# A change to a kernel

A Trainium2 kernel in raw Bass. Each change is traced through the code before it is run; then its result is given, and at the end why.

## The inputs

From the reference program:

~~~python
D_MODEL = 1024
BATCH = 1
SEQ = 1024
DEPTH = 2
N_HEADS = 8
HEAD_DIM = 64
ATT_WIDTH = N_HEADS * HEAD_DIM
POOL_GROUPS = 4
POOL_WIDTH = D_MODEL - ATT_WIDTH
POOL_GROUP_DIM = POOL_WIDTH // POOL_GROUPS
POOL_WINDOWS = (2, 4, 8, 16)
MIX_WIDTH = ATT_WIDTH + POOL_WIDTH
IN_WIDTH = 3 * ATT_WIDTH + POOL_WIDTH
DILATED_BRANCHES = ((128, 1), (512, 4), (2048, 16))
ROT_DIM = HEAD_DIM // 4
ROPE_THETA = 500000.0
N_EXPERT_GROUPS = 4
EXPERTS_PER_GROUP = 4
N_EXPERTS = N_EXPERT_GROUPS * EXPERTS_PER_GROUP
TOP_K_IN_GROUP = 2
D_EXPERT = D_MODEL // 4
RMS_EPS = 1e-6
NEG_INF = -1e30
kernel_name = "hybrid_dilated_attn_pool_hiermoe"
_drawn_inputs = setup_inputs
def setup_inputs(seed: int = 0) -> dict:
    key = jax.random.key(seed)
    ks = jax.random.split(key, 16)
    f32 = jnp.float32
    nrm = lambda k, shape: jax.random.normal(k, shape, dtype=f32)
    return {
        "x": nrm(ks[0], (BATCH, SEQ, D_MODEL)),
        "norm1_gain": 1.0 + 0.02 * nrm(ks[1], (DEPTH, D_MODEL)),
        "w_in": nrm(ks[2], (DEPTH, D_MODEL, IN_WIDTH)) * D_MODEL ** -0.5,
        "q_norm_gain": 1.0 + 0.02 * nrm(ks[3], (DEPTH, HEAD_DIM)),
        "k_norm_gain": 1.0 + 0.02 * nrm(ks[4], (DEPTH, HEAD_DIM)),
        "w_pool": nrm(ks[5], (DEPTH, POOL_GROUPS, POOL_GROUP_DIM, POOL_GROUP_DIM)) * POOL_GROUP_DIM ** -0.5,
        "pool_scale": 1.0 + 0.02 * nrm(ks[6], (DEPTH, POOL_WIDTH)),
        "w_out": nrm(ks[7], (DEPTH, MIX_WIDTH, D_MODEL)) * MIX_WIDTH ** -0.5,
        "norm2_gain": 1.0 + 0.02 * nrm(ks[8], (DEPTH, D_MODEL)),
        "w_group": nrm(ks[9], (DEPTH, D_MODEL, N_EXPERT_GROUPS)) * D_MODEL ** -0.5,
        "b_group": 0.01 * nrm(ks[10], (DEPTH, N_EXPERT_GROUPS)),
        "w_router": nrm(ks[11], (DEPTH, D_MODEL, N_EXPERTS)) * D_MODEL ** -0.5,
        "b_router": 0.01 * nrm(ks[12], (DEPTH, N_EXPERTS)),
        "w_gate": nrm(ks[13], (DEPTH, N_EXPERTS, D_MODEL, D_EXPERT)) * D_MODEL ** -0.5,
        "w_up": nrm(ks[14], (DEPTH, N_EXPERTS, D_MODEL, D_EXPERT)) * D_MODEL ** -0.5,
        "w_down": nrm(ks[15], (DEPTH, N_EXPERTS, D_EXPERT, D_MODEL)) * D_EXPERT ** -0.5,
    }
def setup_inputs(seed=0):
    import zlib
    import numpy as np
    out = dict(_drawn_inputs(seed))
    spreads = {}
    factors = {'q_norm_gain': 6.743, 'k_norm_gain': 8.0, 'b_group': 2.873, 'b_router': 4.261}
    for name, (base, spread) in spreads.items():
        noise = np.random.default_rng([zlib.crc32(name.encode()), seed]).standard_normal(out[name].shape)
        drawn = base * np.exp(spread * noise) if base else spread * noise
        out[name] = __import__('jax').numpy.asarray(drawn.astype(out[name].dtype))
    for name, factor in factors.items():
        out[name] = (out[name] * factor).astype(out[name].dtype)
    return out
~~~

## The kernel

This version passes the check below. Parts that the changes do not touch are left out, as marked.

~~~python
import math
from contextlib import ExitStack
import numpy as np
import concourse.bass as bass
from concourse import mybir
P = 128
DEPTH, SEQ, D = 2, 1024, 1024
HEADS, HD = 8, 64
ATT = HEADS * HD
NG, GD = 4, 128
POOL_WINDOWS = (2, 4, 8, 16)
BRANCHES = ((128, 1), (512, 4), (2048, 16))
ROT, THETA = HD // 4, 500000.0
EG, EPG = 4, 4
NE, FE = EG * EPG, 256
EPS = 1e-6
NEG = -1e30
T = SEQ // P
K = D // P
PAIRS = HEADS // 2
BLOCKS = (2 * SEQ - NE) // P + NE
ROWS = BLOCKS * P
NR = EG + NE
C_MASK, C_ID, C_LOW, C_ONE = 0, SEQ, SEQ + P, SEQ + 2 * P
C_COS = C_ONE + P
C_SIN = C_COS + T * ROT
C_JJ = C_SIN + T * ROT
C_TOK = C_JJ + P
C_DESC = C_TOK + 2 * T
C_THR = C_DESC + 4
# ... lines 31 to 37 stand in the diff
BIAS_R = GQK + 2 * HD
NPAR = BIAS_R + NR
RING = 3
# ... lines 41 to 44 left out
def shape_constants():
    c = np.zeros((P, C_ALL), np.float32)
    row = np.arange(P)[:, None]
    dist = (T - 1) * P + row - np.arange(SEQ)[None, :]
    count = np.zeros(dist.shape, np.int64)
# ... lines 50 to 58 left out
    both = np.concatenate([cos, cos], 1), np.concatenate([-sin, sin], 1)
    for at, table in zip((C_COS, C_SIN), both):
        c[:, at:at + T * ROT] = table.reshape(T, P, ROT).transpose(1, 0, 2).reshape(P, T * ROT)
    c[:, C_JJ:C_JJ + P] = np.arange(P)
    c[:, C_TOK:C_TOK + 2 * T] = np.tile(P * np.arange(T), 2)[None, :] + row + 1
    c[:, C_DESC:C_DESC + 4] = 4 - np.arange(4)
    c[:, C_THR:C_THR + T] = np.where(np.arange(T) > 0, P * np.arange(T), -1)
    e = np.arange(NE)
# ... lines 67 to 72 stand in the diff
    f16 = mybir.dt.float16
    f32, i32, bf16, f32r = mybir.dt.float32, mybir.dt.int32, mybir.dt.bfloat16, mybir.dt.float32r
    ALU, ACT, AX = mybir.AluOpType, mybir.ActivationFunctionType, mybir.AxisListType
    ds = bass.ds
    ctx = ExitStack()
    with ctx:
        def sb(name, shape, dt=f32):
            return ctx.enter_context(nc.sbuf_tensor(name, shape, dt))
        def sem(name):
            return ctx.enter_context(nc.semaphore(name))
# ... lines 83 to 86 left out
        PAD = 16
# ... lines 88 to 90 left out
        AT_Q = AT_K + 4 * SEQ
        big_start = -(-nc.sbuf_base // 32) * 32
        big = sb("big", [P, AT_Q + 4 * SEQ])
# ... lines 94 to 102 left out
        A = sb("arena", [P, 8192])
        cst = sb("cst", [P, C_ALL])
# ... lines 105 to 108 left out
        wpool = sb("wpool", [P, NG, GD])
        st = sb("st", [P, 160])
        gate_w = sb("gate_w", [P, 2, T])
# ... lines 112 to 114 left out
        ps = ctx.enter_context(nc.psum_tensor("ps", [P, 8, 512], f32))
# ... lines 116 to 135 left out
        AT_E, E_GU, E_ALL = AT_V // 2, K * 2 * FE, K * 2 * FE + 2 * D
# ... lines 137 to 141 left out
        def ring(at, size, n=2, inner=None):
# ... lines 143 to 156 left out
        att = kT_r.rearrange("p (a t c) -> p a t c", a=PAIRS, c=P)
        prT = ring(2048, SEQ, inner=P)
# ... lines 159 to 168 stand in the diff
        HALF_GU = K * 2 * FE // 2
        gu_hi = [part(f"gu_hi{i}", at, HALF_GU) for i, at in enumerate((0, 2 * HALF_GU, AT_A))]
        gu_lo = [part(f"gu_lo{i}", at + HALF_GU, HALF_GU) for i, at in enumerate((0, 2 * HALF_GU, AT_A))]
        gain2_row = A[:, 0:D]
        experts = big[:, :]
        def raw_gu(e, h):
            return experts[:, ds(((e + 2) % SLOTS) * E_ALL + AT_E + h * HALF_GU, HALF_GU)]
# ... lines 176 to 179 left out
        low = cst[:, C_LOW:C_LOW + P]
        ones = cst[:, C_ONE:C_ONE + P]
        desc = cst[:, C_DESC:C_DESC + 4]
# ... lines 183 to 218 left out
        poolT_ready = sem("poolT_ready")
        wo_split = sem("wo_split")
        cat_top = sem("cat_top")
        cat_ready = sem("cat_ready")
        op_done = sem("op_done")
        x_upd = sem("x_upd")
        sd2 = sem("sd2")
        xs2_ready = sem("xs2_ready")
        xt2_done = sem("xt2_done")
        h2T_ready = sem("h2T_ready")
        rt_done = sem("rt_done")
        logits = sem("logits")
        ge_ready = sem("ge_ready")
# ... lines 232 to 239 stand in the diff
        routed = sem("routed")
        gate_parts = sem("gate_parts")
        gates_listed = sem("gates_listed")
# ... lines 243 to 247 left out
        xtm_done = sem("xtm_done")
# ... lines 249 to 252 left out
        gu_half = sem("gu_half")
        gu_done = sem("gu_done")
        silu_done = sem("silu_done")
        a_ready = sem("a_ready")
        a_t_done = sem("a_t_done")
        aT_ready = sem("aT_ready")
        dn_done = sem("dn_done")
# ... lines 260 to 263 left out
        s_passed = sem("s_passed")
        def upto(l, per_layer, n):
            return l * per_layer + n + BIAS
# ... lines 267 to 288 left out
            def link(self, ins):
                ins.then_inc(self.s, 1)
                self.n += 1
                self.eng.wait_ge(self.s, self.n)
# ... lines 293 to 295 left out
        def steps(eng, n, body, chain=None, ring=2):
            body(0, 0, 0)
            loops = (n - 2) // ring
            with eng.Fori(0, loops) as j:
                if chain:
                    chain.restart()
                for i in range(1, ring + 1):
                    body(ring * j + i, i % ring, j + i // ring)
            if chain:
                chain.restart()
            for t in range(1 + ring * loops, n):
                body(t, t % ring, t // ring)
# ... lines 308 to 330 left out
        def turns_to(n):
            return n + 1 if n < T else max(T, n - 1)
        def kept(n):
            return n in (T, T + 1)
        SURE = (2 * SEQ // P - 1) // RING
        SPARE = BLOCKS - 2 * SEQ // P
        def before(slot, m):
            return (slot - 1) % RING, m - 1 if slot == 0 else m
        def after(slot, m):
            return (slot + 1) % RING, m + 1 if slot == RING - 1 else m
        def first(t):
            return isinstance(t, int) and t == 0
        def near_end(t, n):
            return isinstance(t, int) and t >= n - 2
        def last(t, n):
            return isinstance(t, int) and t == n - 1
# ... lines 347 to 367 stand in the diff
        block = ctx.enter_context(nc.Block())
        @block.sync
        def _(sp):
# ... lines 371 to 390 left out
            with sp.Fori(0, DEPTH) as l:
                wout = w_out[ds(l, 1), :, :].rearrange("a (k p) n -> p (a k) n", p=P)
                with sp.If(l > 0):
# ... lines 394 to 414 left out
                    sp.sem_inc(s_passed, 1)
                    for t in range(2 + RING, T):
                        sp.dma_start(xr[:, t, :], out[t * P:(t + 1) * P, :]).then_inc(s_again[t], 16)
                    for t in range(2 + RING, T):
# ... lines 419 to 424 stand in the diff
                sp.wait_ge(x_ready, upto(l, T, T))
# ... lines 426 to 596 left out
        def _(a_):
# ... lines 598 to 634 left out
            with a_.Fori(0, DEPTH) as l:
# ... lines 636 to 738 left out
                def store_tokens(t, par_):
                    a_.wait_ge(xs2_ready, upto(l, T, t + 1))
                    a_.dma_start(token_rows[ds(t * P, P), :], xs2[par_]).then_inc(s_tok[par_], 16)
                    a_.dma_start(out[ds(t * P, P), :], xr[:, t, :]).then_inc(s_base, 16)
                def cat_high(t, par_):
                    if not first(t):
                        a_.wait_ge(op_done, upto(l, T, t - 1))
                    sc.activation(cat_hi[par_][:, 0:4, :], attT[:, :, ds(t * P, P)], ACT.Copy)
                    sc.activation(cat_hi[par_][:, 4:8, :], poolT[:, :, ds(t * P, P)], ACT.Copy).then_inc(cat_top, 1)
                a_.wait_ge(at_ev, upto(l, 2 * PAIRS, 2 * PAIRS))
                a_.wait_ge(pv_done, upto(l, 16 * PAIRS, 16 * PAIRS))
                a_.wait_ge(poolT_ready, upto(l, 2 * NG, 2 * NG))
                cat_high(0, 0)
                def out_act(t, par_, m):
# ... lines 753 to 769 stand in the diff
                    return a_.value_load(block_e[0:1, ds(t, 1)], min_val=0, max_val=NE - 1)
                def rows_high(t):
                    a_.wait_ge(xtm_done, upto(l, BLOCKS, t + 1))
                    sc.activation(xgT_hi, ps[:, 0:2, :].rearrange("p a (k n) -> p (a k) n", n=P), ACT.Copy)\
                        .then_inc(xg_top, 1)
                def moe_down(t, slot, m):
                    a_.wait_ge(dn_done, upto(l, BLOCKS, t + 1))
# ... lines 777 to 817 left out
                def maybe_act(t, slot, m):
                    with a_.If(used > t):
                        moe_act(t, slot, m)
                    with a_.Else():
# ... lines 822 to 824 left out
                        if not last(t, BLOCKS):
                            a_.sem_inc(gu_top, 1 if near_end(t, BLOCKS) else 2)
                            a_.sem_inc(xg_top, 1)
# ... lines 828 to 833 stand in the diff
                e1 = expert_of(1)
                for i in range(2):
                    a_.wait_ge(s_tok[i], (l + 1) * (16 * (T // 2)) + 1)
                    a_.sem_inc(s_passed, 1)
                a_.wait_ge(s_base, (l + 1) * (16 * T))
                a_.sem_inc(s_passed, 1)
                rows_high(0)
                raw = raw_gu(e1, 0)
                a_.wait_ge(gu_loaded, upto(l, NE, e1 + 1))
# ... lines 843 to 863 left out
        def _(dve):
# ... lines 865 to 871 stand in the diff
            def rsqrt(ss, sd, r, tmp, scale):
                ch.link(ve.tensor_scalar(tmp, ss, scale, EPS, ALU.mult, ALU.add))
                ch.link(ve.reciprocal(r, sd))
# ... lines 875 to 878 left out
            def times_gain(dst, gain, banks, waited):
                for h in range(2):
                    ins = ve.tensor_tensor(out=dst[:, 4 * h:4 * h + 4, :],
# ... lines 882 to 971 left out
            with dve.Fori(0, DEPTH) as l:
# ... lines 973 to 1043 left out
                for n in range(2 * NG):
                    g, h = n // 2, n % 2
                    dve.wait_ge(pm_done, upto(l, 2 * NG, n + 1))
                    ve.tensor_scalar(poolT[:, g, 512 * h:512 * h + 512], ps[:, n % 4, :],
                                         par[:, PSC + g:PSC + g + 1], None, ALU.mult).then_inc(poolT_ready, 1)
                ch.restart()
                def add_bias(t, par_):
                    dve.wait_ge(rt_done, upto(l, T, t + 1))
                    ve.scalar_tensor_tensor(out=R("lg", NR)[:, ds(t, 1), :],
                                            in0=ps[:, 6 + par_, 0:NR].unsqueeze(1),
                                            scalar=st[:, 8 + par_:9 + par_] if last(t, T) else 1.0,
                                            in1=par[:, BIAS_R:BIAS_R + NR].unsqueeze(1), op0=ALU.mult,
                                            op1=ALU.add).then_inc(logits, 1)
                def gain2(t, par_):
                    dve.wait_ge(xt2_done, upto(l, T, t + 1))
                    if last(t, T):
                        times_gain(h2T[par_], par[:, G2:G2 + K], 4, h2T_ready)
                    else:
                        ve.tensor_copy(h2T[par_], ps[:, 4:6, :].rearrange("p a (k n) -> p (a k) n", n=P)).then_inc(h2T_ready, 1)
                def cat_low(t, par_):
                    dve.wait_ge(cat_top, upto(l, T, t + 1))
                    for c, src in ((0, attT), (4, poolT)):
                        ins = ve.tensor_tensor(out=cat_lo[par_][:, c:c + 4, :], in0=src[:, :, ds(t * P, P)],
                                               in1=cat_hi[par_][:, c:c + 4, :].bitcast(f32), op=ALU.subtract)
# ... lines 1068 to 1169 stand in the diff
                                        op0=ALU.add, op1=ALU.add).then_inc(rows_known, 1)
                ch.link(ve.tensor_copy(start_i[:, 0:NE], R("start")))
                ch.link(ve.tensor_tensor(out=start_i[:, NE:NE + 1], in0=R("start")[:, NE - 1:NE],
                                         in1=R("te")[:, NE - 1:NE], op=ALU.add))
                big = R("tmp3").rearrange("p (j e) -> p j e", e=NE)
                tt(big, cst[:, C_JJ:C_JJ + 32].unsqueeze(2).to_broadcast([P, 32, NE]),
                   R("start").unsqueeze(1).to_broadcast([P, 32, NE]), ALU.is_ge)
# ... lines 1177 to 1183 stand in the diff
                                                op0=ALU.add, op1=ALU.add))
                def gu_low(raw, t, slot, h):
                    dve.wait_ge(gu_top, upto(l, 2 * BLOCKS, 2 * t + h + 1))
                    i = (2 * slot + h) % 3
                    ve.tensor_tensor(out=gu_lo[i], in0=raw, in1=gu_hi[i].bitcast(f32), op=ALU.subtract)\
                        .then_inc(gu_split, 1)
                def expert_of(t):
                    return dve.value_load(block_e[0:1, ds(t, 1)], min_val=0, max_val=NE - 1)
                def rows_evac(t):
                    dve.wait_ge(xg_top, upto(l, BLOCKS, t + 1))
                    ve.tensor_tensor(out=xgT_lo, in0=ps[:, 0:2, :].rearrange("p a (k n) -> p (a k) n", n=P),
# ... lines 1195 to 1200 stand in the diff
                bits = gate_w[:, :, :].rearrange("p k t -> p (k t)").bitcast(i32)
                ve.tensor_scalar(gate_bits[:, 0, :], bits, 0x7FF, None, ALU.bitwise_and)
                ve.tensor_scalar(gate_bits[:, 1, :], bits, 11, 0x7FF, ALU.logical_shift_right, ALU.bitwise_and)
                ch.link(ve.tensor_scalar(gate_bits[:, 2, :], bits, 22, None, ALU.logical_shift_right))
                ch.link(ve.tensor_copy(R("parts"), gate_bits[:, :, :].rearrange("p k c -> p (k c)")))
                parts = R("parts").rearrange("p (k c) -> p k c", k=3)
                tt(R("tmp3", 32), spread(R("blk"), 32), count, ALU.is_equal)
                for k in range(3):
                    ins = ve.tensor_tensor(out=in_gate[:, :, k, :], in0=R("tmp3", 32), in1=spread(parts[:, k, :], 32),
                                           op=ALU.mult)
                ins.then_inc(gate_parts, 1)
                used = dve.value_load(start_i[0:1, NE:NE + 1], min_val=2 * SEQ // P, max_val=BLOCKS)
                def y_evac(t, slot, m):
# ... lines 1214 to 1220 stand in the diff
                                                in1=list_bits[:, 1, :], op0=ALU.logical_shift_left, op1=ALU.bitwise_or))
# ... lines 1222 to 1238 stand in the diff
                        gu_low(raw2, t + 2, (slot + 2) % RING, 0)
# ... lines 1240 to 1278 left out
        @block.tensor
# ... lines 1280 to 1286 stand in the diff
            te.transpose(ps[:, 7, 0:DEPTH * GQK], par_rows, ident[0:DEPTH * GQK, 0:DEPTH * GQK]).then_inc(rows_t, 1)
            def transposes(bank, srcs):
                for i, src in enumerate(srcs):
                    ins = te.transpose(ps[:, bank + i // 4, (i % 4) * P:(i % 4 + 1) * P], src, ident)
# ... lines 1291 to 1293 left out
            with pe.Fori(0, DEPTH) as l:
# ... lines 1295 to 1407 left out
                for n in range(2 * NG):
                    g, h = n // 2, n % 2
                    if n >= 4:
                        pe.wait_ge(poolT_ready, upto(l, 2 * NG, n - 3))
                    te.matmul(ps[:, n % 4, :], wpool[:, g, :], uT[:, g, PAD + 512 * h:PAD + 512 * h + 512],
# ... lines 1413 to 1426 stand in the diff
                    else:
                        pe.wait_ge(xs2_ready, upto(l, T, t + 1))
                    if not first(t):
                        pe.wait_ge(h2T_ready, upto(l, T, t))
                    transposes(4, cols(xr[:, T - 1, :] if last(t, T) else xs2[par_], K)).then_inc(xt2_done, 1)
                def router(t, par_):
                    pe.wait_ge(h2T_ready, upto(l, T, t + 1))
                    for k in range(K):
                        ins = te.matmul(ps[:, 6 + par_, 0:P], h2T[par_][:, k, :],
                                        wr_all[:, ds(l * (K * NR) + k * NR, P)],
                                        start=k == 0, stop=k == K - 1)
                    ins.then_inc(rt_done, 1)
                def out_pe(t, par_, m):
                    if first(t):
                        pe.wait_ge(s_wr, DEPTH * 2 * 16)
                    else:
                        pe.wait_ge(x_upd, upto(l, T, t - 1))
                    pe.wait_ge(cat_ready, upto(l, T, t + 1))
                    if first(t):
                        pe.wait_ge(wo_split, upto(l, 2, 1))
                    project(par_, 0)
                    if first(t):
# ... lines 1449 to 1469 stand in the diff
                    if first(t):
                        pe.wait_ge(routed, upto(l, 1, 1))
                    else:
                        pe.wait_ge(xgT_ready, upto(l, BLOCKS, t))
                    transposes(0, cols(xg[slot], K)).then_inc(xtm_done, 1)
# ... lines 1475 to 1491 left out
                def down(t):
# ... lines 1493 to 1497 left out
                    at = weights(t)
                    for h in range(2):
                        for k in range(2):
                            ins = te.matmul(ps[:, 4 + h, :], aT[:, k, :], big[:, ds(at + (E_GU + k * D + 512 * h), 512)],
                                            start=k == 0, stop=k == 1)
                    ins.then_inc(dn_done, 1)
                xtm(0, 0, 0)
                used = pe.value_load(start_i[0:1, NE:NE + 1], min_val=2 * SEQ // P, max_val=BLOCKS)
# ... lines 1506 to 1512 stand in the diff
                def moe_pe(t, slot, m):
                    pe.wait_ge(xgT_ready, upto(l, BLOCKS, t + 1))
                    if not first(t):
                        pe.wait_ge(a_ready, upto(l, BLOCKS, t))
                    pe.sem_inc(s_passed, 1)
# ... lines 1518 to 1570 left out
~~~

## The check

Each version is built for the chip and then run in the instruction-level simulator with its race detector on. The run must end, and the outputs must be finite and agree with the reference within bounds. A version can fail by a data race, a semaphore race, a deadlock, NaN or inf, wrong values, a read of memory that it has not written, or a refusal by the build. The simulator fills memory that was never written with NaN and refuses most reads of bytes that still belong to an earlier tile. The race detector takes semaphore waits and drains, with what follows from them, as order. Queue order serves between TensorE's matmuls and transposes, except in the row-tile case below; on another engine it does not order a compute instruction's write after an earlier compute instruction's read, whatever the distance. It also counts as data races, when nothing orders them, two engines on one PSUM bank and 32-partition quadrant, reads included; two matmuls from different row tiles of one tiling mode into one bank and quadrant; and two Pool instructions in which different Q7 cores both read or both write the same 16 partitions, the cores being counted from each operand's start partition. A wait on an engine's compute instruction covers its earlier compute instructions. Most reads of SBUF or PSUM bytes last written under another tensor's name are refused, padding included.

## Change 1, to the kernel above

~~~diff
--- before.py
+++ after.py
@@ -31,7 +31,8 @@
 C_LT = C_THR + T
 C_INV = C_LT + NE * NE
 C_SPARE = C_INV + 16
-C_ALL = C_SPARE + 32
+C_BEATS = C_SPARE + 32
+C_ALL = C_BEATS + 32
 G1, G2, PSC = 0, K, 2 * K
 ROWS_A = HEADS * T
 GQK = 2 * K + NG
@@ -67,6 +68,8 @@
     c[:, C_LT:C_LT + NE * NE] = (e[None, :] < e[:, None]).reshape(-1)
     c[:, C_INV:C_INV + 16] = 1.0 / (1.0 + np.arange(16))
     c[:, C_SPARE:C_SPARE + 32] = SEQ + 1 + P * np.minimum(np.arange(32), BLOCKS - 1)[None, :] + row
+    own, other = np.arange(4)[:, None], np.arange(4)[None, :]
+    c[:, C_BEATS:C_BEATS + 32] = np.concatenate([other < own, other > own], 1).reshape(-1)
     return c
 def trunk(nc, x, norm1_gain, w_in, q_norm_gain, k_norm_gain, w_pool, pool_scale, w_out,
           norm2_gain, w_group, b_group, w_router, b_router, w_gate, w_up, w_down, consts, out):
@@ -159,10 +162,11 @@
         pr = [A[:, at:at + SEQ] for at in (1024, 6144, 7168)]
         xs2 = ring(2048, D)
         h2T = ring(4096, D, inner=P)
-        in_row = A[:, 4096:5120].bitcast(f16).rearrange("p (c r) -> p c r", r=P)
+        in_row = [A[:, 6144:6656].bitcast(f16).rearrange("p (t r) -> p t r", r=P),
+                  wpool[:, :, :].rearrange("p g c -> p (g c)").bitcast(f16).rearrange("p (t r) -> p t r", r=P)]
         in_block = A[:, 5120:5376].bitcast(f16).rearrange("p (c b) -> p c b", b=32)
         in_gate = A[:, 5376:6144].bitcast(f16).rearrange("p (c k b) -> p c k b", k=3, b=32)
-        junk2 = A[:, 6144:6656].bitcast(bf16)
+        junk2 = A[:, 1024:1536].bitcast(bf16)
         xg = [xr[:, 2 + i, :] for i in range(RING)]
         xgT_hi = nc.alloc_sbuf_tensor_at("xgT_hi", [P, D], f32r, offset=xr_start)[:, :].rearrange("p (k n) -> p k n", n=P)
         xgT_lo = nc.alloc_sbuf_tensor_at("xgT_lo", [P, D], f32r, offset=xr_start + 4 * D)[:, :].rearrange("p (k n) -> p k n", n=P)
@@ -232,8 +236,9 @@
         ge_exp = sem("ge_exp")
         dm_ready = sem("dm_ready")
         dm_exp = sem("dm_exp")
-        onehots = sem("onehots")
-        ranks = sem("ranks")
+        chosen = sem("chosen")
+        ranked = sem("ranked")
+        counted = sem("counted")
         located = sem("located")
         listed = sem("listed")
         rows_known = sem("rows_known")
@@ -347,21 +352,18 @@
         def spread(ap, n):
             return ap.unsqueeze(2).to_broadcast([ap.shape[0], ap.shape[1], n])
         places, at = {}, 6656
-        for name, n in (("lg", T * NR), ("ge", T * EG), ("ee", T * EG), ("gm", T), ("gs", T), ("pt", T),
-                        ("is1", T * 4), ("sm", T), ("goh", T * EG), ("es", T * EPG), ("m1", T), ("oh1", T * 4),
-                        ("es2", T * EPG), ("m2", T), ("oh2", T * 4), ("dm", T), ("e2", T), ("rd", T),
-                        ("te", NE), ("start", NE), ("cnt", NE), ("posf", 2 * T), ("blk", 2 * T), ("bef", 32), ("M", T * NE),
-                        ("parts", 6 * T), ("spare", 32)):
+        for name, n in (("lg", T * NR), ("M", T * NE), ("Ms", T * NE), ("OH", 2 * T * NE), ("rank", NR), ("goh", EG),
+                        ("rel", 2 * T), ("rb", 2 * T), ("row", 4), ("pick", 4 * NE), ("ge", T * EG), ("ee", T * EG),
+                        ("gm", T), ("gs", T), ("pt", T), ("dm", T), ("e2", T), ("rd", T), ("m12", 2 * T),
+                        ("te", NE), ("start", NE), ("blk", 2 * T)):
             places[name] = A[:, at:at + n]
             at += n
-        assert at <= 8192
-        at = 0
-        for name, n in (("tmp", 512), ("tmp2", 512), ("OH1", T * NE), ("OH2", T * NE), ("off", T * NE),
-                        ("tot", T * NE), ("base", T * NE)):
-            places[name] = A[:, at:at + n]
-            at += n
-        assert at <= 2048
-        places["tmp3"] = A[:, 6144:6656]
+        assert at <= 7680
+        places["spare"], places["parts"] = places["M"][:, 0:32], places["Ms"][:, 0:6 * T]
+        places["bef"] = places["Ms"][:, 64:96]
+        places["beats"], places["over"] = A[:, 1536:1536 + 8 * NR], A[:, 1728:1728 + 4 * T]
+        places["tmp"], places["tmp2"] = A[:, 0:512], A[:, 512:1024]
+        places["tmp3"], places["picked"] = A[:, 4096:4608], A[:, 4608:4608 + 2 * T * NE]
         def R(name, inner=None):
             return places[name].rearrange("p (a b) -> p a b", b=inner) if inner else places[name]
         ROW_PARAMS = ((norm1_gain, G1, K), (norm2_gain, G2, K), (pool_scale, PSC, NG))
@@ -419,6 +421,7 @@
                         sp.wait_ge(s_again[t], l * 16)
                         sp.sem_inc(x_ready, 1)
                 sp.wait_ge(pm_done, upto(l, 2 * NG, 0))
+                sp.wait_ge(gates_listed, upto(l, 1, 0))
                 sp.dma_start(wpool[:, :, :], w_pool[ds(l, 1), :, :, :].rearrange("a g c e -> c (a g) e"))\
                     .then_inc(s_wpool, 16)
                 sp.wait_ge(rows_t, 1)
@@ -753,17 +756,14 @@
                     if not last(t, T):
                         cat_high(t + 1, 1 - par_)
                     a_.wait_ge(x_upd, upto(l, T, t + 1))
-                    if not first(t):
+                    if not (first(t) or last(t, T)):
                         store_tokens(t - 1, 1 - par_)
                     ch.link(sc.activation(junk2, xr[:, t, :], ACT.Square, accum_out=st[:, par_:par_ + 1]))
                     sc.activation(st[:, 2 + par_:3 + par_], st[:, par_:par_ + 1], ACT.Sqrt,
                                       bias=eps, scale=1.0 / D).then_inc(sd2, 1)
                 steps(a_, T, out_act, ch)
+                store_tokens(T - 2, T % 2)
                 store_tokens(T - 1, (T - 1) % 2)
-                a_.wait_ge(ge_ready, upto(l, 1, 1))
-                sc.activation(R("ee"), R("ge"), ACT.Exp).then_inc(ge_exp, 1)
-                a_.wait_ge(dm_ready, upto(l, 1, 1))
-                sc.activation(R("e2"), R("dm"), ACT.Exp).then_inc(dm_exp, 1)
                 def gu_high(raw, t, slot, h):
                     sc.activation(gu_hi[(2 * slot + h) % 3], raw, ACT.Copy).then_inc(gu_top, 1)
                 def expert_of(t):
@@ -828,6 +828,10 @@
                 a_.wait_ge(gu_loaded, upto(l, NE, 1))
                 for h in range(2):
                     gu_high(w_gu[2][:, h * K // 2:(h + 1) * K // 2, :].rearrange("p k n -> p (k n)"), 0, 0, h)
+                a_.wait_ge(ge_ready, upto(l, 1, 1))
+                sc.activation(R("ee"), R("ge"), ACT.Exp).then_inc(ge_exp, 1)
+                a_.wait_ge(dm_ready, upto(l, 1, 1))
+                sc.activation(R("e2"), R("dm"), ACT.Exp).then_inc(dm_exp, 1)
                 a_.wait_ge(routed, upto(l, 1, 1))
                 a_.sem_inc(s_passed, 1)
                 used = a_.value_load(start_i[0:1, NE:NE + 1], min_val=2 * SEQ // P, max_val=BLOCKS)
@@ -865,7 +869,7 @@
             ve = nc.vector
             ch = Chain(dve, s_dve)
             for s in (staged, win_split, r_ready, hT_ready, var_ready, zqk_free, qk_ready, sm_ready, pt1_ev, o_ev,
-                      poolT_ready, cat_ready, x_upd, xs2_ready, h2T_ready, logits, ge_ready, dm_ready, onehots, located, rows_known, routed,
+                      poolT_ready, cat_ready, x_upd, xs2_ready, h2T_ready, logits, ge_ready, dm_ready, chosen, located, rows_known, routed,
                       xgT_ready, a_ready, y0_ready, gate_parts, gu_split):
                 dve.sem_inc(s, BIAS)
             ch.link(ve.memset(wr_all[:, DEPTH * K * NR:], 0.0))
@@ -1068,102 +1072,109 @@
                     ins.then_inc(cat_ready, 1)
                 cat_low(0, 0)
                 dve.wait_ge(s_gain2, l * 16 + 16)
+                lg = R("lg", NR)
+                OH = R("OH").rearrange("p (t k e) -> p t k e", k=2, e=NE)
+                rel, rb, blk = (R(name).rearrange("p (k t) -> p t k", k=2) for name in ("rel", "rb", "blk"))
+                ranks = ps[:, 6, P:P + T * NE].rearrange("p (t e) -> p t e", e=NE)
+                counts = ps[:, 7, P:P + NE]
+                def tt(out_, a, b, op):
+                    ch.link(ve.tensor_tensor(out=out_, in0=a, in1=b, op=op))
+                def choose(t):
+                    dve.wait_ge(logits, upto(l, T, t + 1))
+                    sets = lg[:, t, :].rearrange("p (a e) -> p a e", e=4)
+                    others = sets.unsqueeze(2).to_broadcast([P, NR // 4, 4, 4])
+                    own = sets.unsqueeze(3).to_broadcast([P, NR // 4, 4, 4])
+                    beats = R("beats").rearrange("p (a e c) -> p a e c", e=4, c=8)
+                    ve.tensor_tensor(out=beats[:, :, :, 0:4], in0=others, in1=own, op=ALU.is_ge)
+                    tt(beats[:, :, :, 4:8], others, own, ALU.is_gt)
+                    tt(R("beats", 32), R("beats", 32),
+                       cst[:, C_BEATS:C_BEATS + 32].unsqueeze(1).to_broadcast([P, NR // 4, 32]), ALU.mult)
+                    ch.link(ve.tensor_reduce(R("rank"), R("beats", 8), AX.X, ALU.add))
+                    ch.link(ve.tensor_scalar(R("goh"), R("rank")[:, 0:EG], 0.0, None, ALU.is_equal))
+                    places = R("rank")[:, EG:NR].rearrange("p (g e) -> p g e", e=EPG)
+                    group = spread(R("goh"), EPG)
+                    ve.scalar_tensor_tensor(out=R("M", NE)[:, t, :].rearrange("p (g e) -> p g e", e=EPG), in0=places,
+                                            scalar=2.0, in1=group, op0=ALU.is_lt, op1=ALU.mult).then_inc(chosen, 1)
+                    for k in range(2):
+                        ins = ve.scalar_tensor_tensor(out=OH[:, t, k, :].rearrange("p (g e) -> p g e", e=EPG), in0=places,
+                                                      scalar=float(k), in1=group, op0=ALU.is_equal, op1=ALU.mult)
+                    ch.link(ins)
+                    dve.wait_ge(chosen, upto(l, T, t + 1))
+                    if t < T - 1:
+                        Ms, M = R("Ms", NE), R("M", NE)
+                        if t:
+                            tt(Ms[:, t + 1, :], Ms[:, t, :], M[:, t, :], ALU.add)
+                        else:
+                            ch.link(ve.tensor_copy(Ms[:, 1, :], M[:, 0, :]))
+                def place(a, b):
+                    n = b - a
+                    dve.wait_ge(ranked, upto(l, T, b))
+                    pick = R("pick")[:, 0:2 * n * NE].rearrange("p (t k e) -> p t k e", k=2, e=NE)
+                    tt(pick, OH[:, a:b, :, :], ranks[:, a:b, :].unsqueeze(2).to_broadcast([P, n, 2, NE]), ALU.mult)
+                    ch.link(ve.tensor_reduce(rel[:, a:b, :], pick, AX.X, ALU.add))
+                    over = R("over")[:, 0:2 * n * (T - 1)].rearrange("p (t k j) -> p t k j", k=2, j=T - 1)
+                    limits = cst[:, C_THR + 1:C_THR + T].unsqueeze(1).unsqueeze(1).to_broadcast([P, n, 2, T - 1])
+                    tt(over, rel[:, a:b, :].unsqueeze(3).to_broadcast([P, n, 2, T - 1]), limits, ALU.is_ge)
+                    ch.link(ve.tensor_reduce(rb[:, a:b, :], over, AX.X, ALU.add))
+                    row = R("row")[:, 0:2 * n].rearrange("p (t k) -> p t k", k=2)
+                    ch.link(ve.scalar_tensor_tensor(out=row, in0=rb[:, a:b, :], scalar=-float(P), in1=rel[:, a:b, :],
+                                                    op0=ALU.mult, op1=ALU.add))
+                    for k in range(2):
+                        ins = ve.tensor_tensor(out=in_row[k][:, a:b, :], in0=spread(row[:, :, k], P),
+                                               in1=cst[:, C_JJ:C_JJ + P].unsqueeze(1).to_broadcast([P, n, P]),
+                                               op=ALU.is_equal)
+                    ch.link(ins)
                 def out_dve(t, par_, m):
                     if not last(t, T):
                         cat_low(t + 1, 1 - par_)
                     if not first(t):
                         gain2(t - 1, 1 - par_)
+                    if last(t, T):
+                        add_bias(t - 1, 1 - par_)
+                        choose(t - 1)
+                        place(t - 2, t - 1)
                     dve.wait_ge(op_done, upto(l, T, t + 1))
                     ve.tensor_tensor(out=xr[:, t, :], in0=ps[:, 2 * par_:2 * par_ + 2, :].rearrange("p a c -> p (a c)"),
                                          in1=xr[:, t, :], op=ALU.add).then_inc(x_upd, 1)
                     if last(t, T):
-                        add_bias(t - 1, 1 - par_)
                         gain2(t, par_)
                     dve.wait_ge(sd2, upto(l, T, t + 1))
                     r = st[:, 8 + par_:9 + par_]
                     rsqrt(st[:, par_:par_ + 1], st[:, 2 + par_:3 + par_], r, st[:, 6:7], 1.0 / D)
+                    if last(t, T):
+                        add_bias(t, par_)
+                        choose(t)
                     dve.wait_ge(s_tok[par_], l * (16 * (T // 2)) + 16 * m + 1)
                     ve.scalar_tensor_tensor(out=xs2[par_], in0=xr[:, t, :], scalar=r, in1=gain2_row,
                                             op0=ALU.mult, op1=ALU.mult).then_inc(xs2_ready, 1)
                     if not (first(t) or last(t, T)):
                         add_bias(t - 1, 1 - par_)
-                steps(dve, T, out_dve, ch)
-                add_bias(T - 1, (T - 1) % 2)
-                dve.wait_ge(logits, upto(l, T, T))
-                lg = R("lg", NR)
-                gl, el = lg[:, :, 0:EG], lg[:, :, EG:NR]
-                dsc = desc.unsqueeze(1).to_broadcast([P, T, 4])
-                def tt(out_, a, b, op):
-                    ch.link(ve.tensor_tensor(out=out_, in0=a, in1=b, op=op))
-                def first_of_max(vals, m, onehot):
-                    tt(R("is1", 4), vals, spread(m, 4), ALU.is_equal)
-                    tt(R("is1", 4), R("is1", 4), dsc, ALU.mult)
-                    ch.link(ve.tensor_reduce(R("sm"), R("is1", 4), AX.X, ALU.max))
-                    tt(onehot, dsc, spread(R("sm"), 4), ALU.is_equal)
-                ch.link(ve.tensor_reduce(R("gm"), gl, AX.X, ALU.max))
-                ch.link(ve.tensor_tensor(out=R("ge", EG), in0=gl, in1=spread(R("gm"), EG), op=ALU.subtract))
-                dve.sem_inc(ge_ready, 1)
-                first_of_max(gl, R("gm"), R("goh", EG))
-                tmp4 = R("tmp")[:, 0:T * 16].rearrange("p (t e g) -> p t e g", e=EPG, g=EG)
-                tt(tmp4, el.rearrange("p t (g e) -> p t e g", g=EG),
-                   R("goh", EG).unsqueeze(2).to_broadcast([P, T, EPG, EG]), ALU.mult)
-                ch.link(ve.tensor_reduce(R("es", EPG), tmp4, AX.X, ALU.add))
-                ch.link(ve.tensor_reduce(R("m1"), R("es", EPG), AX.X, ALU.max))
-                first_of_max(R("es", EPG), R("m1"), R("oh1", 4))
-                ch.link(ve.scalar_tensor_tensor(out=R("es2"), in0=R("oh1"), scalar=NEG, in1=R("es"),
-                                                op0=ALU.mult, op1=ALU.add))
-                ch.link(ve.tensor_reduce(R("m2"), R("es2", EPG), AX.X, ALU.max))
-                tt(R("dm"), R("m2"), R("m1"), ALU.subtract)
-                dve.sem_inc(dm_ready, 1)
-                first_of_max(R("es2", EPG), R("m2"), R("oh2", 4))
-                for OH, oh in (("OH1", "oh1"), ("OH2", "oh2")):
-                    tt(R(OH).rearrange("p (t g e) -> p t g e", g=EG, e=EPG),
-                       R("goh", EG).unsqueeze(3).to_broadcast([P, T, EG, EPG]),
-                       R(oh, 4).unsqueeze(2).to_broadcast([P, T, EG, EPG]), ALU.mult)
-                ve.tensor_tensor(out=R("M"), in0=R("OH1"), in1=R("OH2"), op=ALU.add).then_inc(onehots, 1)
-                dve.wait_ge(ge_exp, upto(l, 1, 1))
-                ch.link(ve.tensor_reduce(R("gs"), R("ee", EG), AX.X, ALU.add))
-                ch.link(ve.reciprocal(R("pt"), R("gs")))
-                dve.wait_ge(dm_exp, upto(l, 1, 1))
-                ch.link(ve.tensor_scalar(R("rd"), R("e2"), 1.0, None, ALU.add))
-                ch.link(ve.reciprocal(R("rd"), R("rd")))
-                tt(gate_w[:, 0, :], R("rd"), R("pt"), ALU.mult)
-                tt(gate_w[:, 1, :], gate_w[:, 0, :], R("e2"), ALU.mult)
-                dve.wait_ge(ranks, upto(l, 1, 1))
-                ch.link(ve.tensor_copy(R("tot"), ps[:, 1, 0:T * NE]))
-                tot, off = R("tot", NE), R("off", NE)
-                ch.link(ve.memset(off[:, 0, :], 0.0))
-                for t in range(1, T):
-                    tt(off[:, t, :], off[:, t - 1, :], tot[:, t - 1, :], ALU.add)
-                tt(R("cnt"), off[:, T - 1, :], tot[:, T - 1, :], ALU.add)
+                        choose(t - 1)
+                        if t >= 2:
+                            place(t - 2, t - 1)
+                for t in range(T):
+                    out_dve(t, t % 2, t // 2)
+                dve.wait_ge(counted, upto(l, 1, 1))
                 big = R("tmp")[:, 0:NE * T].rearrange("p (e t) -> p e t", t=T)
-                tt(big, spread(R("cnt"), T), cst[:, C_THR:C_THR + T].unsqueeze(1).to_broadcast([P, NE, T]), ALU.is_gt)
+                tt(big, spread(counts, T), cst[:, C_THR:C_THR + T].unsqueeze(1).to_broadcast([P, NE, T]), ALU.is_gt)
                 ch.link(ve.tensor_reduce(R("te"), big, AX.X, ALU.add))
                 big = R("tmp")[:, 0:NE * NE].rearrange("p (e f) -> p e f", f=NE)
                 tt(big, R("te").unsqueeze(1).to_broadcast([P, NE, NE]),
                    cst[:, C_LT:C_LT + NE * NE].rearrange("p (e f) -> p e f", f=NE), ALU.mult)
                 ch.link(ve.tensor_reduce(R("start"), big, AX.X, ALU.add))
-                base = R("base", NE)
-                ch.link(ve.scalar_tensor_tensor(out=base, in0=R("start").unsqueeze(1).to_broadcast([P, T, NE]),
-                                                scalar=float(P), in1=off, op0=ALU.mult, op1=ALU.add))
-                ch.link(ve.tensor_tensor(out=R("base"), in0=ps[:, 0, 0:T * NE], in1=R("base"), op=ALU.add))
-                for k, OH in enumerate(("OH1", "OH2")):
-                    tt(R("tmp")[:, 0:T * NE], R(OH), R("base"), ALU.mult)
-                    ch.link(ve.tensor_reduce(R("posf")[:, k * T:(k + 1) * T],
-                                             R("tmp")[:, 0:T * NE].rearrange("p (t e) -> p t e", e=NE), AX.X, ALU.add))
+                place(T - 2, T)
+                big = R("tmp")[:, 0:2 * T * NE].rearrange("p (t k e) -> p t k e", k=2, e=NE)
+                tt(big, OH, R("start").unsqueeze(1).unsqueeze(1).to_broadcast([P, T, 2, NE]), ALU.mult)
+                ch.link(ve.tensor_reduce(blk, big, AX.X, ALU.add))
+                tt(R("blk"), R("blk"), R("rb"), ALU.add)
                 count = cst[:, C_JJ:C_JJ + 32].unsqueeze(1).to_broadcast([P, 2 * T, 32])
-                ch.link(ve.tensor_scalar(R("blk"), R("posf"), 1.0 / P, None, ALU.mult))
-                tt(R("tmp", 32), spread(R("blk"), 32), count, ALU.is_ge)
-                ch.link(ve.tensor_reduce(R("blk"), R("tmp", 32), AX.X, ALU.add))
-                ch.link(ve.tensor_scalar(R("blk"), R("blk"), -1.0, None, ALU.add))
                 tt(R("tmp2", 32), spread(R("blk"), 32), count, ALU.is_equal)
-                tt(in_block, R("tmp2", 32), spread(cst[:, C_TOK:C_TOK + 2 * T], 32), ALU.mult)
-                ch.link(ve.scalar_tensor_tensor(out=R("posf"), in0=R("blk"), scalar=-float(P), in1=R("posf"),
-                                                op0=ALU.mult, op1=ALU.add))
-                for k in range(2):
-                    ve.tensor_tensor(out=in_row[:, k * T:(k + 1) * T, :], in0=spread(R("posf")[:, k * T:(k + 1) * T], P),
-                                     in1=cst[:, C_JJ:C_JJ + P].unsqueeze(1).to_broadcast([P, T, P]),
-                                     op=ALU.is_equal).then_inc(located, 1)
+                ve.tensor_tensor(out=in_block, in0=R("tmp2", 32), in1=spread(cst[:, C_TOK:C_TOK + 2 * T], 32),
+                                 op=ALU.mult).then_inc(located, 1)
+                gl, el = lg[:, :, 0:EG], lg[:, :, EG:NR]
+                ch.link(ve.tensor_reduce(R("gm"), gl, AX.X, ALU.max))
+                ch.link(ve.tensor_tensor(out=R("ge", EG), in0=gl, in1=spread(R("gm"), EG), op=ALU.subtract))
+                dve.sem_inc(ge_ready, 1)
                 dve.wait_ge(listed, upto(l, 1, 1))
                 ch.link(ve.tensor_scalar(R("spare"), ps[:, 2, 0:32], 0.0, float(2 * SEQ), ALU.is_equal, ALU.mult))
                 ve.scalar_tensor_tensor(out=row_tok[:, :], in0=ps[:, 2, 0:32], scalar=-1.0, in1=R("spare"),
@@ -1177,7 +1188,13 @@
                 ch.link(ve.tensor_reduce(R("bef"), big, AX.X, ALU.add))
                 ve.tensor_scalar(block_e[:, :], R("bef"), -1.0, None, ALU.add).then_inc(routed, 1)
                 dve.wait_ge(routed, upto(l, 1, 1))
+                dve.wait_ge(rows_known, upto(l, 1, 1))
                 dve.sem_inc(s_passed, 1)
+                picked = R("picked").rearrange("p (t k e) -> p t k e", k=2, e=NE)
+                tt(picked, OH, el.unsqueeze(2).to_broadcast([P, T, 2, NE]), ALU.mult)
+                ch.link(ve.tensor_reduce(R("m12", 2), picked, AX.X, ALU.add))
+                tt(R("dm"), R("m12", 2)[:, :, 1], R("m12", 2)[:, :, 0], ALU.subtract)
+                dve.sem_inc(dm_ready, 1)
                 ch.link(ve.tensor_scalar(R("spare"), ps[:, 2, 0:32], 0.0, None, ALU.is_equal))
                 tt(R("spare"), R("spare"), cst[:, C_SPARE:C_SPARE + 32], ALU.mult)
                 ch.link(ve.scalar_tensor_tensor(out=row_dst[:, :], in0=ps[:, 2, 0:32], scalar=-1.0, in1=R("spare"),
@@ -1195,6 +1212,14 @@
                                      in1=xgT_hi.bitcast(f32), op=ALU.subtract).then_inc(xgT_ready, 1)
                 for h in range(2):
                     gu_low(w_gu[2][:, h * K // 2:(h + 1) * K // 2, :].rearrange("p k n -> p (k n)"), 0, 0, h)
+                dve.wait_ge(ge_exp, upto(l, 1, 1))
+                ch.link(ve.tensor_reduce(R("gs"), R("ee", EG), AX.X, ALU.add))
+                ch.link(ve.reciprocal(R("pt"), R("gs")))
+                dve.wait_ge(dm_exp, upto(l, 1, 1))
+                ch.link(ve.tensor_scalar(R("rd"), R("e2"), 1.0, None, ALU.add))
+                ch.link(ve.reciprocal(R("rd"), R("rd")))
+                tt(gate_w[:, 0, :], R("rd"), R("pt"), ALU.mult)
+                tt(gate_w[:, 1, :], gate_w[:, 0, :], R("e2"), ALU.mult)
                 rows_evac(0)
                 dve.wait_ge(s_base, (l + 1) * (16 * T))
                 dve.sem_inc(s_passed, 1)
@@ -1214,7 +1239,8 @@
                     dve.wait_ge(dn_done, upto(l, BLOCKS, t + 1))
                     dve.wait_ge(y1_ready, upto(l, BLOCKS, t + 2 - RING))
                     ve.tensor_copy(y[slot][:, 0:512], ps[:, 4, :]).then_inc(y0_ready, 1)
-                gu_low(raw_gu(expert_of(1), 0), 1, 1, 0)
+                e1, e2 = expert_of(1), expert_of(2)
+                gu_low(raw_gu(e1, 0), 1, 1, 0)
                 dve.wait_ge(gates_listed, upto(l, 1, 1))
                 ch.link(ve.tensor_copy(list_bits[:, :, :].rearrange("p k b -> p (k b)"), ps[:, 7, 0:96]))
                 ch.link(ve.scalar_tensor_tensor(out=list_bits[:, 1, :], in0=list_bits[:, 2, :], scalar=11,
@@ -1222,17 +1248,21 @@
                 ch.link(ve.scalar_tensor_tensor(out=list_gate[:, :].bitcast(i32), in0=list_bits[:, 1, :], scalar=11,
                                                 in1=list_bits[:, 0, :], op0=ALU.logical_shift_left, op1=ALU.bitwise_or))
                 def moe_dve(t, slot, m):
-                    if not last(t, BLOCKS):
+                    if first(t):
+                        raw, raw2 = raw_gu(e1, 1), raw_gu(e2, 0)
+                    elif not last(t, BLOCKS):
                         raw = raw_gu(expert_of(t + 1), 1)
-                    if not near_end(t, BLOCKS):
-                        raw2 = raw_gu(expert_of(t + 2), 0)
-                    if not last(t, BLOCKS):
+                        if not near_end(t, BLOCKS):
+                            raw2 = raw_gu(expert_of(t + 2), 0)
+                    if not (first(t) or last(t, BLOCKS)):
                         gu_low(raw, t + 1, (slot + 1) % RING, 1)
                     dve.wait_ge(silu_done, upto(l, BLOCKS, t + 1))
                     ve.scalar_tensor_tensor(out=act, in0=ps[:, 2, FE:2 * FE], scalar=list_gate[:, ds(t, 1)], in1=sg,
                                             op0=ALU.mult, op1=ALU.mult).then_inc(a_ready, 1)
                     if not last(t, BLOCKS):
                         rows_evac(t + 1)
+                    if first(t):
+                        gu_low(raw, t + 1, (slot + 1) % RING, 1)
                     if not first(t):
                         y_evac(t - 1, *before(slot, m))
                     if not near_end(t, BLOCKS):
@@ -1280,7 +1310,7 @@
         def _(pe):
             te = nc.tensor
             for s in (xt_done, z_done, tqk_done, s_done, pt0_done, pt1_done, pv_done, at_done, pm_done,
-                      op_done, xt2_done, rt_done, ranks, listed, gates_listed, xtm_done, gu_done, gu_half, a_t_done, dn_done):
+                      op_done, xt2_done, rt_done, ranked, counted, listed, gates_listed, xtm_done, gu_done, gu_half, a_t_done, dn_done):
                 pe.sem_inc(s, BIAS)
             pe.wait_ge(s_id, 16)
             pe.wait_ge(s_rows, 3 * 16)
@@ -1413,14 +1443,21 @@
                                   start=True, stop=True).then_inc(pm_done, 1)
                 pe.wait_ge(poolT_ready, upto(l, 2 * NG, 2 * NG))
                 pe.wait_ge(at_ev, upto(l, 2 * PAIRS, 2 * PAIRS))
-                def project(par_, h):
+                def project(par_, h, ks=range(K)):
                     hi = w_o_hi[h].rearrange("p (k n) -> p k n", k=K)
                     lo = w_o_lo[h].rearrange("p (k n) -> p k n", k=K)
-                    for k in range(K):
+                    for k in ks:
                         for n, (a, b) in enumerate(((cat_hi, hi), (cat_hi, lo), (cat_lo, hi))):
                             ins = te.matmul(ps[:, 2 * par_ + h, :], a[par_][:, k, :], b[:, k, :],
                                             start=k == 0 and n == 0, stop=k == K - 1 and n == 2)
                     return ins
+                def rank(t):
+                    pe.wait_ge(chosen, upto(l, T, t + 1))
+                    out_ = ps[:, 6, P + t * NE:P + (t + 1) * NE]
+                    ins = te.matmul(out_, low, R("M", NE)[:, t, :], start=True, stop=t == 0)
+                    if t:
+                        ins = te.matmul(out_, ones, R("Ms", NE)[:, t, :], start=False, stop=True)
+                    ins.then_inc(ranked, 1)
                 def xt2(t, par_):
                     if last(t, T):
                         pe.wait_ge(x_upd, upto(l, T, T))
@@ -1449,21 +1486,32 @@
                         pe.wait_ge(wo_split, upto(l, 2, 2))
                     if not first(t):
                         xt2(t - 1, 1 - par_)
-                    project(par_, 1).then_inc(op_done, 1)
-                    if not first(t):
+                    if last(t, T):
+                        project(par_, 1, range(K // 2))
                         pe.wait_ge(logits, upto(l, T, t - 1))
                         router(t - 1, 1 - par_)
-                steps(pe, T, out_pe)
+                        rank(t - 2)
+                        project(par_, 1, range(K // 2, K)).then_inc(op_done, 1)
+                    else:
+                        project(par_, 1).then_inc(op_done, 1)
+                        if not first(t):
+                            pe.wait_ge(logits, upto(l, T, t - 1))
+                            router(t - 1, 1 - par_)
+                        if t >= 2:
+                            rank(t - 2)
+                for t in range(T):
+                    out_pe(t, t % 2, t // 2)
                 xt2(T - 1, (T - 1) % 2)
+                rank(T - 2)
                 router(T - 1, (T - 1) % 2)
-                pe.wait_ge(onehots, upto(l, 1, 1))
-                te.matmul(ps[:, 0, 0:T * NE], low, R("M"), start=True, stop=True)
-                te.matmul(ps[:, 1, 0:T * NE], ones, R("M"), start=True, stop=True).then_inc(ranks, 1)
-                for k in range(2):
-                    pe.wait_ge(located, upto(l, 2, k + 1))
-                    for c in range(k * T, (k + 1) * T):
-                        ins = te.matmul(ps[:, 2, 0:32], in_row[:, c, :], in_block[:, c, :],
-                                        start=c == 0, stop=c == 2 * T - 1)
+                pe.wait_ge(chosen, upto(l, T, T))
+                te.matmul(ps[:, 7, P:P + NE], ones, R("Ms", NE)[:, T - 1, :], start=True, stop=False)
+                te.matmul(ps[:, 7, P:P + NE], ones, R("M", NE)[:, T - 1, :], start=False, stop=True).then_inc(counted, 1)
+                rank(T - 1)
+                pe.wait_ge(located, upto(l, 1, 1))
+                for c in range(2 * T):
+                    ins = te.matmul(ps[:, 2, 0:32], in_row[c // T][:, c % T, :], in_block[:, c, :],
+                                    start=c == 0, stop=c == 2 * T - 1)
                 ins.then_inc(listed, 1)
                 def xtm(t, slot, m):
                     pe.wait_ge(s_xg[slot], l * (16 * USES[slot]) + 16 * (m + 1))
@@ -1506,7 +1554,7 @@
                 def list_gates():
                     pe.wait_ge(gate_parts, upto(l, 1, 1))
                     for c in range(2 * T):
-                        ins = te.matmul(ps[:, 7, 0:96], in_row[:, c, :],
+                        ins = te.matmul(ps[:, 7, 0:96], in_row[c // T][:, c % T, :],
                                         in_gate[:, c, :, :].rearrange("p k b -> p (k b)"),
                                         start=c == 0, stop=c == 2 * T - 1)
                     ins.then_inc(gates_listed, 1)
~~~

### Trace

1. Hunks in order.
- `C_BEATS`: 32 more columns in `cst`, filled with `other < own`, `other > own`.
- `in_row` becomes two fp16 views, `A[:, 6144:6656]` and `wpool`; `junk2` moves to `A[:, 1024:1536]`.
- `onehots`, `ranks` give way to `chosen`, `ranked`, `counted`.
- `places` is relaid from 6656; `beats` at 1536, `over` 1728, `tmp3` 4096, `picked` 4608.
- SP waits on `gates_listed` before the `wpool` load.
- ACT: `store_tokens(T-2)` leaves the loop; both `Exp` move behind `gu_high`.
- DVE: `choose`, `place` run inside an unrolled `out_dve`; they read `ps[:, 6, 128:256]` and `ps[:, 7, 128:144]`; `located` fires once; gate arithmetic moves later; `moe_dve` is reordered for t=0.
- PE: `project` takes `ks`; `rank(t)` writes `ps[:, 6, P+16t : P+16t+16]`; count matmuls go to bank 7; the list matmuls read `in_row[c // T]`.

2. Arena space. With T=8, NR=20, NE=16: 160+128+128+256+20+4+16+16+4+64+32+32+48+16+16+16+16 = 972, so `at` ends at 7628, under 7680. `beats` spans 1536..1696, `over` needs at most 2·2·7 = 28 of its 32. `cst` grows by 128 bytes a partition; the total cannot be formed from the printed lines.

3. Bank 6 now has three users: `router(t)` with even t, `rank(t)` for every t, and DVE readers `add_bias` (even t) and `place`. Bank 7 holds odd routers, read by `add_bias` with odd t. Values below are in-layer counts. `op_done` reaches t+1 at the end of `project(par_, 1)` in `out_pe(t)`, which is issued before that trip's router and rank for t<7.

4. PE order for trips 0 to 6: `out_pe(1)`: router(0), bank 6. `out_pe(2)`: router(1), bank 7, rank(0). `out_pe(3)`: router(2), bank 6, rank(1). `out_pe(4)`: router(3), rank(2). `out_pe(5)`: router(4), rank(3). `out_pe(6)`: router(5), rank(4).
DVE tail of `out_dve(t)`: `add_bias(t-1)`, `choose(t-1)`, `place(t-2, t-1)`.

5. Does rank(t-2) collide with `add_bias`? `out_dve(3)`: `add_bias(2)` waits `rt_done` 3 and reads bank 6. rank(1) directly follows router(2) on PE and waits `chosen` 2. That increment comes from `choose(1)` in `out_dve(2)`, long before `add_bias(2)`. So rank(1) is not ordered after `add_bias(2)`. In the other direction `add_bias(2)` has waited on `rt_done` 3 and `op_done` 4, both raised by matmuls issued before rank(1). `sd2`, `s_tok` and `cat_top` come from ACT, which waits on `x_upd`, `op_done` and `xs2_ready`, none later than rank(1). The `ranked` 2 wait sits in `place(1, 2)`, after `add_bias(2)`. `gain2(2)` waits `xt2_done` 3, from `xt2(2)` in `out_pe(3)`, also before rank(1). Result: the PE write `ps[:, 6, 144:160]` and the DVE read `ps[:, 6, 0:20]` are unordered, all 128 partitions, one bank.

6. Is a different column range a way out? The Trainium skill, "PSUM — Partial Sum Buffer", states that two engines on one bank and quadrant collide even at disjoint addresses, and the check counts it so. In timing, both start the moment router(2) completes, since `chosen` 2 was needed by nothing later than that. The pair is unordered on every schedule. It recurs with rank(3) against `add_bias(4)`.

7. Anything earlier? rank(0) in `out_pe(2)` waits `chosen` 1, which follows `add_bias(0)` through the `logits` wait in `choose(0)`; `add_bias(1)` reads bank 7. That trip is ordered. `place(0, 1)` at the end of `out_dve(2)` reads bank 6 after `ranked` 1. router(2) waits `logits` 2 (`add_bias(1)`, before the place) and `h2T_ready` 3, from `gain2(2)` in `out_dve(3)`. That copy follows `place(0, 1)` on DVE, whose PSUM read is chained by `tt`, and a wait on an engine's compute instruction covers its earlier compute instructions. Likewise `place(1, 2)` against rank(2): router(3) waits `h2T_ready` 4 from `out_dve(4)`, which closes it.

8. Last trip. PE: router(6) to bank 6, then rank(5) waiting `chosen` 6 from `out_dve(6)`. DVE `add_bias(6)` waits `rt_done` 7 only, ahead of the `op_done` 8 wait. The same unordered pair appears a third time. Later `place(6, 8)` waits `ranked` 8, and `counts` is read after `counted`.

9. Deadlock in the trips before the finding? rank(t-2) needs `chosen` t-1 from `out_dve(t-1)`, which needs `op_done` t and `rt_done` t-1, both issued earlier. `place(t-2, t-1)` needs `ranked` t-1 from `out_pe(t)`, which needs `cat_ready` t+1 and `h2T_ready` t, both given at the head of `out_dve(t)`, except `cat_ready` t+1, given in `out_dve(t-1)`. No cycle. For t=7, `out_dve(7)` waits `s_tok[1]` at 16·3+1: stores of tokens 1, 3, 5, the last in `out_act(6)`, independent of the moved store of token 6. ACT's `dm_ready` wait precedes its `routed` wait; DVE raises `routed`, then `dm_ready`, needing only `listed` and `rows_known`. The `gu_low` calls that need ACT come after `dm_ready`, and `gu_high` precedes the exps, so this resolves too.

10. Split accumulation in `out_pe(7)`: `project(1, 1)` uses bank 3, with router and rank on bank 6 between its halves, so the written-bits of bank 3 are untouched. rank's `start=True` clears bits of bank 6, not data; its second matmul adds onto the columns just written. Earlier rank columns survive router writes to 0:128.

11. New reads and their writers. `Ms[:, 0, :]` is never written and never read: rank(0) skips it and `choose(0)` copies. rank(t) reads `Ms[t]`, written in `choose(t-1)` and chained, before `chosen` t+1. `in_row[1]` is a bitcast of `wpool`, the same tensor name. Its first write in `place(0, 1)` follows `ranked` 1, later on PE than the pooling matmuls that read `wpool`; the next load waits `gates_listed`, raised after the last reader `list_gates`. `in_row[0]` lies on `pr[1]` and `junk2` on `pr[0]`; the attention readers of those are in lines left out. `tmp` at `A[:, 0:512]` overwrites `gain2_row`, read by the `xs2` instruction of t=7 just before; the next instruction waits only `counted`, which follows `chosen` 8, raised before that `xs2` instruction. That is a write after a read on DVE with no wait on `xs2_ready`: a second, later race.

12. Operand legality. Each DVE instruction takes at most one PSUM input (`ranks`, `counts`), with four-dimensional patterns at most; the comparisons write fp32 or fp16 SBUF. No refusal follows from the printed lines.

13. Weighing. First met is rank(1) writing bank 6 in `out_pe(3)` of layer 0 while `add_bias(2)` reads it, unordered on every schedule; rank(3), rank(5) and the `gain2_row` overwrite come after. The forecast is a failure by data race, a PSUM bank conflict between TensorE and VectorE.

Verdict before the run: it fails with a data race (chance of passing: 4 in 100).

### Result

The version failed with a data race.

~~~text
PsumBankConflict: PSUM bank conflict (core 0): DVE READ(ps) and the earlier PE WRITE(ps) both use PSUM bank 6, partitions 0-31, and nothing orders them: the earlier instruction is PE instruction #2028 and engine DVE is only synchronized with PE instructions through #2026.
Prior Instruction I-9929 :  PE Matmult out=[dt.float32@ps_set+3216:[[4096, 128], [1, 16]]] in=[dt.float32@arena_set+6960:[[8192, 128], [1, 16]], dt.float32@cst_set+1280:[[2156, 128], [1, 128]]] start_tensor_calc=False stop_tensor_calc=True tile_size=(128, 128) tile_position=(0, 0)  update:S[ranked]++1
Current Instruction I-5528 : DVE TensorScalarPtr wait:S[rt_done]>=R[DVE_tmp_3968] out=[dt.float32@arena_set+6696:[[8192, 128], [1, 20]]] in=[dt.float32@ps_set+3072:[[4096, 128], [1, 20]], 1, dt.float32@par_set+148:[[168, 128], [1, 20]]] op0=AluOpType.mult reverse0=False op1=AluOpType.add reverse1=False apply_transpose=False is_tensor_scalar_addr=False is_scalar_tensor_tensor=True is_tensor_tensor_scan=False negate_second_output=False  update:S[logits]++1
~~~

## Trying a fix

Step 5 found it: PE #2028 is `rank(1)`, writing bank 6 columns 144:160; DVE's `rt_done` wait covers only #2026, the end of `router(2)`. Steps 6 and 8 add `rank(3)` and `rank(5)`. Step 13's later `gain2_row` overwrite needs its own `xs2_ready` wait.

~~~diff
--- before.py
+++ after.py
@@ -1155,4 +1155,5 @@
                 for t in range(T):
                     out_dve(t, t % 2, t // 2)
+                dve.wait_ge(xs2_ready, upto(l, T, T))
                 dve.wait_ge(counted, upto(l, 1, 1))
                 big = R("tmp")[:, 0:NE * T].rearrange("p (e t) -> p e t", t=T)
@@ -1489,15 +1490,17 @@
                     if last(t, T):
                         project(par_, 1, range(K // 2))
+                        pe.wait_ge(h2T_ready, upto(l, T, t))
+                        rank(t - 2)
                         pe.wait_ge(logits, upto(l, T, t - 1))
                         router(t - 1, 1 - par_)
-                        rank(t - 2)
                         project(par_, 1, range(K // 2, K)).then_inc(op_done, 1)
                     else:
                         project(par_, 1).then_inc(op_done, 1)
+                        if t >= 2:
+                            pe.wait_ge(h2T_ready, upto(l, T, t))
+                            rank(t - 2)
                         if not first(t):
                             pe.wait_ge(logits, upto(l, T, t - 1))
                             router(t - 1, 1 - par_)
-                        if t >= 2:
-                            rank(t - 2)
                 for t in range(T):
                     out_pe(t, t % 2, t // 2)
~~~

With `rank(t - 2)` before `router(t - 1)`, the `rt_done` wait of `add_bias(t - 1)` covers both. The added `h2T_ready` wait keeps `rank(t - 2)` behind the bank 6 read of `place(t - 3, t - 2)`; `router` already needed that count, so no cycle arises. The `xs2_ready` wait orders `tmp` after the last `gain2_row` read. The remaining risk is a hidden fault in the reordered expert phase or lines left out. Chance of passing: 73 in 100.

The patched version passed the check.

The pass bears out the swap with its `h2T_ready` wait and the `xs2_ready` wait together; no run tested either alone, and the patched version was not run on a chip. The patch cures the fault: each rank in the loop now precedes the router whose `rt_done` count the bias read awaits, and the next rank waits for a `chosen` count raised after that read. It gives up no part of the change. `router(t - 1)` now also stands behind the `chosen` t-1 wait of `rank(t - 2)`, while that rank already stood behind `h2T_ready` t through the router. By the code, with `rank(t - 2)` left after `router(t - 1)`, a wait for `logits` t before the rank would also serve for the bank. Ahead of the router that wait could not be met, since `add_bias(t - 1)` needs `rt_done` t.

## Why change 1 failed

Rule, from the Trainium skill, "PSUM — Partial Sum Buffer": two engines on one bank and quadrant need an order, even at disjoint columns.

Before the change the rank matmuls used banks 0 and 1 after `onehots`, so they shared no bank with `add_bias`.

For `tmp` over `gain2_row`, queue order on DVE does not order a write after an earlier read. Before the change the wait on `logits` T, raised by `add_bias(T - 1)` after the last `xs2` instruction, covered it. No run reported that race.

On a chip, by that page, an overlap in time raises `PSUM_COLLISION` and can corrupt the logits read; not run.

The trace in hindsight. Step 5 decided it, with the exact pair that the message reports.

Step 6 is false in "both start the moment router(2) completes": `add_bias(2)` also stands behind the `x_upd` add, the `sd2` 4 wait, `rsqrt` and the `xs2` instruction of `out_dve(3)`. The pair is unordered; overlap in time is not certain.

Step 11 is false in "`Ms[:, 0, :]` is never written and never read": `parts` is `places["Ms"][:, 0:6 * T]`, columns 0 to 47, written and read later.

Step 1 is false in saying that `choose` and `place` read `ps[:, 7, 128:144]`: `counts` is read after the loop, by the comparison that feeds `te`, and `choose` reads no PSUM. The verdict does not rest on it.

The `pr` overlaps in step 11 and the space total in step 2 rested on left-out lines. The failing run settles that the build accepted space and operands; the pass of the patched version shows no race over those overlaps. The repeats with rank(3) and rank(5) were not reported by a run.

To carry over. When a change moves a matmul into a PSUM bank and quadrant that another engine already reads or writes, list every PE write there issued after the increment that each such access waits on, and look for an order in either direction; different columns do not separate them, while different quadrants do.
